# A change to a kernel

A Trainium2 kernel in raw Bass for eight cores. Each change is traced through the code before it is run; then its result is given, and at the end why.

## The inputs

From the reference program:

~~~python
D_MODEL = 2048
BATCH = 2
SEQ = 4096
DEPTH = 1
CHUNK = 64
N_MEM = 256
EPS = 1e-6
NEG = -1e30
MLA_HEADS = 8
MLA_NOPE = 128
MLA_ROPE = 64
MLA_V = 128
MLA_QLORA = 512
MLA_KVLORA = 256
MLA_WIDTH = MLA_HEADS * MLA_V
ROPE_THETA = 10000.0
QUERY_BLOCK = 128
SWA_HEADS = 8
SWA_KV_HEADS = 2
SWA_HEAD_DIM = 64
SWA_WIDTH = SWA_HEADS * SWA_HEAD_DIM
SWA_KV_WIDTH = SWA_KV_HEADS * SWA_HEAD_DIM
WINDOW = 128
WINDOW_CHUNKS = WINDOW // CHUNK
SWA_BLOCK = 128
MEM_HEADS = 4
MEM_HEAD_DIM = 128
MEM_WIDTH = MEM_HEADS * MEM_HEAD_DIM
MIX_WIDTH = MLA_WIDTH + SWA_WIDTH + MEM_WIDTH
N_BUCKETS = 32
MAX_DISTANCE = 128
IN_SIZES = (
    MLA_QLORA,
    MLA_KVLORA,
    MLA_ROPE,
    MLA_WIDTH,
    SWA_WIDTH,
    SWA_KV_WIDTH,
    SWA_KV_WIDTH,
    SWA_WIDTH,
    MEM_WIDTH,
    MEM_WIDTH,
)
IN_WIDTH = 4160
kernel_name = "hybrid_mla_swa_sink_memory_block"
def setup_inputs(seed: int = 0) -> dict:
    key = jax.random.key(seed)
    ks = jax.random.split(key, 16)
    f32 = jnp.float32
    def nrm(k, shape, scale):
        return jax.random.normal(k, shape, f32) * scale
    def gain(k, shape):
        return 1.0 + 0.05 * jax.random.normal(k, shape, f32)
    return {
        "x": jax.random.normal(ks[0], (BATCH, SEQ, D_MODEL), f32),
        "mem": jax.random.normal(ks[1], (BATCH, N_MEM, D_MODEL), f32),
        "norm_in": gain(ks[2], (DEPTH, D_MODEL)),
        "w_in": nrm(ks[3], (DEPTH, D_MODEL, IN_WIDTH), D_MODEL ** -0.5),
        "norm_q": gain(ks[4], (DEPTH, MLA_QLORA)),
        "norm_kv": gain(ks[5], (DEPTH, MLA_KVLORA)),
        "w_uq": nrm(ks[6], (DEPTH, MLA_QLORA, MLA_HEADS * (MLA_NOPE + MLA_ROPE)), MLA_QLORA ** -0.5),
        "w_ukv": nrm(ks[7], (DEPTH, MLA_KVLORA, MLA_HEADS * (MLA_NOPE + MLA_V)), MLA_KVLORA ** -0.5),
        "attn_sinks": nrm(ks[8], (DEPTH, SWA_HEADS), 0.5),
        "rel_bias": nrm(ks[9], (N_BUCKETS, SWA_HEADS), 0.5),
        "norm_mem": gain(ks[10], (DEPTH, D_MODEL)),
        "w_mem_kv": nrm(ks[11], (DEPTH, D_MODEL, 2 * MEM_WIDTH), D_MODEL ** -0.5),
        "w_out": nrm(ks[12], (DEPTH, MIX_WIDTH, D_MODEL), MIX_WIDTH ** -0.5),
        "norm_final": gain(ks[13], (D_MODEL,)),
    }
~~~

## The kernel

This version passes the check below. Parts that the changes do not touch are left out, as marked.

~~~python
import contextlib
import numpy as np
import concourse.bass as bass
import concourse.mybir as mybir
from concourse.bass_utils import run_bass_kernel_spmd
F32 = mybir.dt.float32
BF16 = mybir.dt.bfloat16
I32 = mybir.dt.int32
AF = mybir.ActivationFunctionType
ALU = mybir.AluOpType
D = 2048
S = 4096
NB = 2
KB = 1024
SB0 = 16512
SBMAX = 229376
EPS = 1e-6
BIG = 30000.0
MLA_SCALE = 192.0 ** -0.5
MEM_SCALE = 128.0 ** -0.5
C_CQ, C_CKV, C_KPE, C_ZMLA, C_QSWA, C_KSWA, C_VSWA, C_ZSWA, C_QMEM, C_ZMEM = (
    0, 512, 768, 832, 1856, 2368, 2496, 2624, 3136, 3648)
ROLES = ((0, 1344), (1344, 1088), (2432, 896), (3328, 768))
ROLE_OF = (0, 3, 1, 2)
ROLE_AT = (1, 0, 2, 3)
NMAX = 11
SHORT = 30.0
PIN_X, PIN_W, PIN_E, PIN_GV, PIN_O = 0, 32768, 49152, 51200, 51360
def split4(t0, n):
    out = []
    while n > 0:
        k = min(4, n)
        out.append((t0, k))
        t0 += k
        n -= k
    return out
def tiles_of(role):
    t0, n = ROLES[role]
    s = t0 // 128
    return s, (t0 + n + 127) // 128 - s
def units_of(role):
    s, n = tiles_of(role)
    own = split4(s, n) if n != 9 else [(s, 4), (s + 4, 3), (s + 7, 2)]
    rest = split4(0, s)
    if rest:
        rest = [rest[-1]] + rest[:-1]
    return own, rest
TUNE = [(64, 200, 60, 1.7, .12, .5, 202, False), (48, 140, 40, 1.0, .12, .16, 204, False),
        (32, 200, 40, 2.5, .12, .16, 196, False), (48, 200, 60, 1.4, .2, .35, 196, True)]
class Stub:
    def __getitem__(self, k):
        return self
    def rearrange(self, *a, **k):
        return self
    def unsqueeze(self, *a):
        return self
    def to_broadcast(self, *a):
        return self
STUB = Stub()
def bisect_in(l, x):
    k = len(l)
    while k and l[k - 1] > x:
        k -= 1
    l.insert(k, x)
class Buf:
    __slots__ = ("t", "size", "first", "last", "off", "parts", "init", "name", "left", "pin")
class Part:
    __slots__ = ("buf", "w", "r", "bank", "rq", "lw", "lr", "old")
# ... lines 69 to 71 left out
class Prog:
    ENG = ("pe", "act", "dve", "pool", "sp")
    CE = ("pe", "act", "dve", "pool")
    LAT = {"pe": 0.3, "act": 0.2, "dve": 0.2, "pool": 0.25}
    def __init__(self, nc, sems, plan, tag, DB, pins):
        self.pins = pins
        self.nc = nc
        self.sem = sems
        self.plan = plan
        self.tag = tag
        self.DB = DB
        self.all = []
        self.bufs = []
        self.banks = []
    def buf(self, name, shape, dtype, pin=None):
# ... lines 87 to 89 left out
        b.size = (int(np.prod(shape[1:])) * (2 if dtype == BF16 else 4) + 31) // 32 * 32
        b.first = b.last = None
        b.parts = []
        b.init = None
# ... lines 94 to 96 left out
        else:
            b.off = self.plan["off"][len(self.bufs)]
            b.t = self.pins.get(pin)
        if b.t is None:
            b.t = self.nc.alloc_sbuf_tensor_at("%s_%s_%d" % (name, self.tag, len(self.bufs)), list(shape), dtype,
# ... lines 102 to 106 left out
    def part(self, buf, bank=None):
        p = Part()
        p.buf = buf
        p.w, p.r = [], []
        p.bank = bank
        p.rq = None
        p.old = False
        p.lw, p.lr = None, []
        if buf is not None:
            buf.parts.append(p)
        return p
    def new(self, name, shape, dtype, pin=None):
        b = self.buf(name, shape, dtype, pin)
        return b.t, self.part(b)
    def bank(self, n):
        v = len(self.banks)
        if n == 2 and v % 2:
            self.banks.append(None)
            v += 1
        for i in range(n):
            self.banks.append([self.part(None, v + i), n, v])
        return v
    def bpart(self, v):
        return self.banks[v][0]
    def dbk(self, v):
        return STUB if self.plan is None else self.DB[self.plan["bank"][v] // 2]
    def pf(self, v, c0, c1, p0=0, p1=128):
        if self.plan is None:
            return STUB
        b = self.plan["bank"][v]
        o = (b % 2) * 512
        return self.DB[b // 2][p0:p1, o + c0:o + c1]
    def op(self, eng, fn, reads=(), writes=(), cost=0.0, what="", glue=False, prio=0, rows=None):
        o = Op()
        o.i = len(self.all)
        o.eng = {eng: (fn, cost)} if isinstance(eng, str) else eng
        o.reads, o.writes = list(reads), list(writes)
# ... lines 144 to 149 left out
        o.prio = o.i + prio
        self.all.append(o)
        return o
    def dma(self, q, out_ap, in_ap, reads=(), writes=(), mb=1.0, out=False, what="", prio=0):
        o = self.op(q, lambda e: e.dma_start(out=out_ap, in_=in_ap), reads, writes, 0.4 if q == "sp" else 0.6, what,
                    prio=prio)
        o.mb = mb
        o.out = out
        o.load = not reads
    def graph(self):
        for o in self.all:
            o.succ = []
            o.npred = 0
            o.est = {e: 0.0 for e in o.eng}
            o.start = None
        for o in self.all:
            pred = {}
            def add(j):
                pred[j.i] = j
# ... lines 169 to 191 left out
    def schedule(self, limit, pewin, look, lload):
        self.graph()
        n = len(self.all)
        free = {e: 8.0 for e in self.ENG}
        ready = {e: set() for e in self.ENG}
        fifo = {e: [o for o in self.all if o.load and e in o.eng] for e in self.ENG}
        pes = [o for o in self.all if "pe" in o.eng]
        pehead = 0
        bankers = [o for o in self.all if o.banks]
        bankp = 0
        qfree = {"sp": 8.0, "pool": 8.0}
# ... lines 203 to 206 left out
        left = {}
        for o in self.all:
            for v in o.banks:
                left[v] = left.get(v, 0) + 1
        phys = {}
        bfree = [0.0] * 8
# ... lines 213 to 216 left out
        def room(add, when, lim):
            when = max(when, popped)
            if live + add <= lim:
                return when
            need = live + add - lim
            for t, size in gone:
                need -= size
                if need <= 0:
                    return max(when, t)
            return None
        def find(v, when):
# ... lines 228 to 242 left out
            return best
        for o in self.all:
            if o.npred == 0:
                for e in o.eng:
                    ready[e].add(o)
        count = 0
        while count < n:
# ... lines 250 to 254 left out
            mark = pes[pehead].i if pehead < len(pes) else n
            while bankp < len(bankers) and all(v in phys for v in bankers[bankp].banks):
                bankp += 1
            firstb = bankers[bankp].i if bankp < len(bankers) else n
            best = None
            for e in self.ENG:
                cand = []
                for o in ready[e]:
# ... lines 263 to 276 left out
                    if len(o.eng) > 1 and any(max(free[x], o.est[x]) + o.eng[x][1] < fin - 0.01 for x in o.eng):
                        continue
                    add = sum(b.size for b in o.bufs if b.first is None)
                    if add:
                        lim = limit - (0 if o.i <= head else min(24576, 6144 + 256 * (o.i - head)) if o.load else 4096 if o.i < mark + 40 else 8192)
                        if o.load:
                            for q in fifo:
                                for x in fifo[q]:
                                    if x.i >= o.i:
                                        break
                                    lim -= sum(b.size for b in x.bufs if b.first is None)
                        s = room(add, s, lim)
                        if s is None:
# ... lines 290 to 344 left out
            for b in o.bufs:
                b.last = max(b.last or 0.0, o.end)
                if b.left == 0:
                    bisect_in(gone, (b.last, b.size))
            while gone and gone[0][0] <= s:
                popped = gone[0][0]
# ... lines 351 to 362 left out
            if e == "pe":
                nxt = [x for x in self.all[o.i + 1:o.i + 12] if x.glue]
                glued = nxt[0] if o.what == "front" and not o.glue and nxt else None
            for j in o.succ:
                for x in j.est:
                    lat = self.LAT.get(e, 0.0) if x != e else (0.0 if e == "pe" else 0.07)
                    j.est[x] = max(j.est[x], o.end + lat)
                j.npred -= 1
                if j.npred == 0:
                    for x in j.eng:
                        ready[x].add(j)
        order = sorted(range(n), key=lambda i: (self.all[i].start, i))
        bank = {}
        for v in phys:
            for i in range(self.banks[v][1]):
                bank[v + i] = phys[v] + i
        span = max(o.end for o in self.all)
        return dict(order=order, bank=bank, eng=[next(iter(o.eng)) for o in self.all], span=span)
    def layout(self, plan, limit):
        pos = {i: k for k, i in enumerate(plan["order"])}
        first, last = {}, {}
        ids = {id(b): k for k, b in enumerate(self.bufs)}
        for o in self.all:
            for b in o.bufs:
                k = ids[id(b)]
                first[k] = min(first.get(k, 1 << 30), pos[o.i])
                last[k] = max(last.get(k, -1), pos[o.i])
        todo = sorted(first)
        size = [b.size for b in self.bufs]
        best = None
        orders = (lambda i: -size[i] * (last[i] - first[i] + 50), lambda i: (-size[i], first[i]),
                  lambda i: -(last[i] - first[i]), lambda i: (first[i], -size[i]),
                  lambda i: -size[i] * (last[i] - first[i] + 500), lambda i: -size[i] * size[i] * (last[i] - first[i] + 20))
        rnd = np.random.RandomState(7)
        for _ in range(16):
            w = {i: rnd.uniform(0.6, 1.4) * size[i] * (last[i] - first[i] + 100) for i in todo}
            orders += (lambda i, w=w: -w[i],)
        for key in orders:
# ... lines 401 to 407 left out
            for i in sorted((i for i in todo if i not in place), key=key):
                hit = sorted((place[j], place[j] + size[j]) for j in done if first[j] <= last[i] and first[i] <= last[j])
                at = 0
                for lo, hi in hit:
# ... lines 412 to 419 left out
        if best[0] <= limit:
            best = (best[0], self.spread(best[1], first, last, limit))
        plan["off"] = [best[1].get(i, 0) for i in range(len(self.bufs))]
        plan["top"] = best[0]
        return best[0] <= limit
    def spread(self, place, first, last, limit):
        ids = sorted(first)
        b = [self.bufs[i] for i in ids]
        at, size = np.array([place[i] for i in ids]), np.array([x.size for x in b])
        fi, la = np.array([first[i] for i in ids]), np.array([last[i] for i in ids])
        t0, t1 = np.array([x.first for x in b]), np.array([x.last for x in b])
        for _ in range(2):
            for k in sorted(range(len(ids)), key=lambda k: t0[k]):
# ... lines 433 to 448 left out
    def finish(self):
        plan = self.plan
        self.ops = {e: [] for e in self.ENG}
        self.cnt = {e: 0 for e in self.CE}
        self.known = {e: {} for e in self.ENG}
        self.dq = {"sp": 0, "pool": 0}
        self.dcnt = {}
        self.outs = {}
        real = [self.part(None, i) for i in range(8)]
        opened = []
        rows = None
        for i in plan["order"]:
            o = self.all[i]
            e = plan["eng"][i]
            fn = o.eng[e][0]
            reads = [p if p.bank is None else real[plan["bank"][p.bank]] for p in o.reads]
            writes = [p if p.bank is None else real[plan["bank"][p.bank]] for p in o.writes]
            for p in reads + writes:
                b = p.buf
                if b is None or b.init is not None:
                    continue
                ev = ({}, {})
                for x in opened:
                    if x.off < b.off + b.size and b.off < x.off + x.size:
                        for q in x.parts:
                            for d, l in zip(ev, (q.w, q.r)):
                                for k, v in l:
                                    d[k] = max(d.get(k, 0), v)
                b.init = True
                opened.append(b)
                for q in b.parts:
                    q.w, q.r, q.old = list(ev[0].items()), list(ev[1].items()), True
            wl = self._waits(e, reads, writes)
            if e == "pool" and o.mb is None:
                if (o.rows or (None, None)) != (rows or (None, None)) and self.known[e].get(e, 0) < self.cnt[e]:
                    self.known[e][e] = self.cnt[e]
                    wl = [w for w in wl if w[0] != e] + [(e, self.cnt[e])]
                rows = o.rows
            if o.mb is None:
                self.cnt[e] += 1
                ev = (e, self.cnt[e])
                key = e
            else:
                j = self.dq[e] % len(self.sem["q" + e])
                self.dq[e] += 1
                key = ("q" + e, j)
                was = self.dcnt.get(key, 0)
                if was and self.known[e].get(key, 0) < was:
                    self.known[e][key] = was
                    wl.append((key, was))
                self.dcnt[key] = was + 16
                ev = (key, was + 16)
                if o.out:
                    self.outs[key] = was + 16
            self.ops[e].append((wl, fn, key, o.eng[e][1] if o.mb is None else o.mb, o.what))
            for p in reads:
                if p.bank is not None:
                    p.rq = e
                p.r = [x for x in p.r if x[0] != ev[0]] + [ev]
            for p in writes:
                p.w, p.r, p.rq, p.old = [ev], [], None, False
    def _waits(self, eng, reads, writes):
        need = {}
        def add(l):
            for k, v in l:
                if v > need.get(k, 0):
                    need[k] = v
        for p in reads:
            add(p.w)
            if p.bank is not None and p.rq is not None and p.rq != eng:
                add(p.r)
        for p in writes:
            add(x for x in p.w if x[0] != eng or eng == "pool" or p.bank is not None or p.old)
            add(p.r)
        kn = self.known[eng]
        wl = []
        for k, v in need.items():
            if (eng == "pe" and k == "pe") or kn.get(k, 0) >= v:
                continue
            kn[k] = v
            wl.append((k, v))
        return wl
    def semof(self, k):
        return self.sem[k] if isinstance(k, str) else self.sem[k[0]][k[1]]
    def replay(self, eng, handle, a, b):
        for wl, fn, sig, _, _ in self.ops[eng][a:b]:
            for k, v in wl:
                handle.wait_ge(self.semof(k), v)
            fn(handle).then_inc(self.semof(sig), 16 if isinstance(sig, tuple) else 1)
        if eng == "sp" and b is None:
            for k, v in self.outs.items():
                handle.wait_ge(self.semof(k), v)
class Banks:
    def __init__(self, P):
        self.P = P
    def __getitem__(self, v):
        return self.P.bpart(v)
class Role:
    def __init__(self, P, role, dr):
        self.P = P
        self.role = role
        self.dr = dr
        self.s, self.n = tiles_of(role)
        self.NT = ROLES[role][1]
        self.own, self.rest = units_of(role)
        self.units = self.own + self.rest
        self.no = len(self.own)
        self.T = [k * 128 for _, k in self.units]
        a, e = ROLES[role][0], sum(ROLES[role])
        self.qo = [max(0, a - 128 * t) for t, _ in self.own]
        self.TQ = [min(128 * (t + k), e) - max(128 * t, a) for t, k in self.own]
        self.O0 = [sum(self.TQ[:u]) for u in range(self.no)]
        self.xoff = [2048 * sum(self.T[:u]) for u in range(len(self.units))]
        self.PS = Banks(P)
        self.later = []
    def ps1(self):
        return self.P.bank(1)
    def ps2(self):
        return self.P.bank(2)
    def rel(self, *bs):
        pass
    def pf(self, b, c0, c1, p0=0, p1=128):
        return self.P.pf(b, c0, c1, p0, p1)
    def pair(self, b, T):
        return self.P.dbk(b)[:, :].rearrange("p (a b) -> p a b", b=512)[:, :, 0:T]
    def act(self, func, out, in_, reads, writes, n, **kw):
        self.P.op("act", lambda e: e.activation(out=out, in_=in_, func=func, **kw), reads, writes, 0.19 + n / 1200.0)
    def tt(self, op, out, a, b, reads, writes, n, fast=False, pool=False, rows=None):
        fn = lambda e: e.tensor_tensor(out=out, in0=a, in1=b, op=op)
        eng = {"dve": (fn, (n / (2 if fast else 1) + 151) / 960.0)}
        if pool:
            eng["pool"] = (fn, n * 2.4 / 960 + 0.1)
        if pool == "only":
            del eng["dve"]
        self.P.op(eng, fn, reads, writes, rows=rows)
    def stt(self, out, a, sc, b, op0, op1, reads, writes, n):
        self.P.op("dve", lambda e: e.scalar_tensor_tensor(out=out, in0=a, scalar=sc, in1=b, op0=op0, op1=op1),
                  reads, writes, (n + 151) / 960.0)
    def cp(self, out, in_, reads, writes, n, eng="dve"):
        d = {"dve": (lambda e: e.tensor_copy(out=out, in_=in_), (n + 151) / 960.0),
             "act": (lambda e: e.activation(out=out, in_=in_, func=AF.Copy), 0.19 + n / 1200.0)}
        if eng != "both":
            d = {eng: d[eng]}
        self.P.op(d, None, reads, writes)
    def gain(self, out, in_, g, reads, writes, n, pool=True):
        fn = lambda e: e.tensor_scalar(out=out, in0=in_, scalar1=g, scalar2=None, op0=ALU.mult)
        d = {"dve": (fn, (n / 2 + 151) / 960.0),
             "act": (lambda e: e.activation(out=out, in_=in_, func=AF.Copy, scale=g), 0.29 + n / 1200.0)}
        if pool:
            d["pool"] = (fn, n * 3.2 / 960 + 0.1)
        self.P.op(d, None, reads + [self.gvp], writes)
    def mm(self, lst, reads, writes, what="", glue=False):
        def fn(e):
            for out, l, r, s0, s1, _ in lst:
                ins = e.matmul(out, lhsT=l, rhs=r, start=s0, stop=s1, skip_group_check=True)
            return ins
        c = sum(max(x[5], 60) / 2350.0 + 0.0025 for x in lst)
        self.P.op("pe", fn, reads, writes, c, what, bool(glue))
        return c
    def soon(self, k, fn):
        self.later.append([k, fn])
    def job_done(self):
        for x in self.later:
            x[0] -= 1
        while self.later and min(x[0] for x in self.later) <= 0:
            i = next(i for i, x in enumerate(self.later) if x[0] <= 0)
            self.later.pop(i)[1]()
    def flush(self):
        while self.later:
            self.later.pop(0)[1]()
    def merge(self, streams):
# ... lines 620 to 622 left out
        while any(live):
# ... lines 624 to 638 left out
            else:
                if not any(live):
                    break
                idle += 1
                assert idle < 50, "streams wait for each other"
                self.job_done()
    def load_rest(self, u, q0, q1):
        T = self.T[u]
        t, parts = self.x[u]
        src = self.dr["xu"][self.xoff[u] + q0 * 512 * T:self.xoff[u] + q1 * 512 * T]
        ws = [parts[k] for k in range(len(parts)) if q0 * len(parts) <= k * 4 < q1 * len(parts)]
        self.P.dma("pool", t[:, 4 * q0:4 * q1, :].rearrange("p (q k) t -> p q (k t)", k=4),
                   src.rearrange("(q p c) -> p q c", p=128, c=4 * T), writes=ws,
                   mb=(q1 - q0) * T / 512.0, what="x")
    def load_own(self, u, q):
        T = self.T[u]
        pin = PIN_X + q * 8192 if u == 0 else None
        t, p = self.P.new("xs", [128, 4, T], F32, pin)
        o = self.xoff[u] + q * 512 * T
        self.P.dma("pool" if u < 2 else "sp", t[:, :, :].rearrange("p k t -> p (k t)"),
                   self.dr["xu"][o:o + 512 * T].rearrange("(p c) -> p c", c=4 * T),
                   [self.ready[-1][1]] if u > 1 else [], [p], mb=T / 512.0, what="xs")
        self.xs[u, q] = (t, p)
    def scale_own(self, u, q):
        st, sp = self.xs[u, q]
        x, parts = self.x[u]
        for k in range(4):
            kc = 4 * q + k
            self.gain(x[:, kc, :], st[:, k, :], self.g_in[:, kc:kc + 1], [sp], [parts[q]], self.T[u])
    def new_x(self, u, nparts):
        b = self.P.buf("x", [128, 16, self.T[u]], BF16)
        self.x[u] = (b.t, [self.P.part(b) for _ in range(nparts)])
    def xa(self, u, kc):
        return self.x[u][0][:, kc, :]
    def xp(self, u):
        return self.x[u][1]
    def square(self, key, q, src, sp, T):
        P = self.P
        st, stp = P.new("sq", [128, 4, T], BF16)
        self.act(AF.Square, st[:, :, :], src, [sp], [stp], 4 * T)
        if q == 0:
            self.qt[key] = (st, stp)
            return
        qt, qp = self.qt[key]
        self.tt(ALU.add, qt[:, :, :], qt[:, :, :], st[:, :, :], [qp, stp], [qp], 4 * T, True, q < 3)
        if q == 3:
            self.tt(ALU.add, qt[:, 0:2, :], qt[:, 0:2, :], qt[:, 2:4, :], [qp], [qp], 2 * T, True)
    def stat(self, key, T):
        P = self.P
# ... lines 688 to 703 left out
    def group(self, u, c0, b, t0=0, t1=None):
        t1 = self.T[u] if t1 is None else t1
        w, wp = self.wkv[u >= self.no]
        return self.mm([(self.pf(b, 0, t1 - t0), w[:, kc, c0:c0 + 128], self.xa(u, kc)[:, t0:t1], kc == 0,
                         kc == 15, t1 - t0) for kc in range(16)], wp[0:4] + self.xp(u), [self.PS[b]], "kv")
    def latent_a(self, u, p):
        T = self.T[u]
        P = self.P
        s2, s2p = P.new("sq2", [128, 2, T], BF16)
        self.act(AF.Square, s2[:, :, :], self.pair(p, T), [self.PS[p], self.PS[p + 1]], [s2p], 2 * T)
        return s2, s2p
    def latent_b(self, u, p, s2, s2p):
        T = self.T[u]
        P = self.P
# ... lines 718 to 733 left out
    def kpe(self, us):
        P = self.P
# ... lines 736 to 752 left out
        bx, by = P.buf("kpx", [128, Tm], BF16), P.buf("kpy", [128, Tm], BF16)
        u_, w_, x_, y_ = bu.t, bw.t, bx.t, by.t
        up, wp, xp, yp = ([P.part(z) for _ in us] for z in (bu, bw, bx, by))
# ... lines 756 to 776 left out
    def swa_kv(self, u, t0, at):
        b = self.ps1()
        b2 = self.ps1()
        yield self.group(u, 256, b, t0)
        yield self.group(u, 384, b2, t0)
        self.swa_put(u, b, b2, t0, at)
    def swa_put(self, u, b, b2, t0, at):
        P = self.P
        T = self.T[u] - t0
# ... lines 786 to 789 left out
        def tr():
            b = self.ps1()
            n = T // 128
            self.mm([(self.pf(b, i * 128, i * 128 + 128), v_[:, i * 128:i * 128 + 128], self.idb, True, True, 128)
                     for i in range(n)], [vp, self.idbp], [self.PS[b]], "tr")
            self.cp(self.vv[:, at // 128:at // 128 + n, :], self.pf(b, 0, T).rearrange("p (a b) -> p a b", b=128),
                    [self.PS[b]], [self.vvp], T)
            self.rel(b)
        self.soon(1, tr)
    def fetch(self, u):
        if u < self.no:
            self.new_x(u, 4)
            for q in range(4):
                self.load_own(u, q)
        else:
            self.new_x(u, 2)
            self.load_rest(u, 0, 2)
            self.load_rest(u, 2, 4)
    def unit(self, u):
        for q in range(4):
            if u < self.no:
                self.scale_own(u, q)
                self.square(u, q, self.xs[u, q][0][:, :, :], self.xs[u, q][1], self.T[u])
            else:
                x, parts = self.x[u]
                self.square(u, q, x[:, 4 * q:4 * q + 4, :], parts[q // 2], self.T[u])
    def load_w(self):
        if not self.todo:
            return
        kind, c = self.todo.pop(0)
        if kind in ("mk", "mv"):
            src = self.dr["wmk"][c + (4 if kind == "mv" else 0)]
        else:
            src = self.dr["wti"][{"cq": 0, "zA": 4, "zS": 12, "zM": 16, "qs": 20, "qm": 24}[kind] + c]
        w, wp = self.P.new("w", [128, 16, 128], BF16)
        self.P.dma("pool", w[:, :, :].rearrange("p a b -> p (a b)"), src, writes=[wp], what="w")
        self.ready.append((w, wp))
    def proj(self, w, wp, u, what):
        b = self.ps1()
        T, q = self.TQ[u], self.qo[u]
        c = self.mm([(self.pf(b, 0, T), w[:, kc, :], self.xa(u, kc)[:, q:q + T], kc == 0, kc == 15, T) for kc in range(16)],
                    [wp] + self.xp(u), [self.PS[b]], what)
        return b, c
    def cq_norm(self, u):
        P = self.P
# ... lines 835 to 850 left out
    def own_stream(self):
        P = self.P
# ... lines 853 to 900 left out
                    def tr(c=c, v_=v_, vp=vp):
                        b = self.ps1()
                        self.mm([(self.pf(b, i * 128, i * 128 + 128), v_[:, i * 128:i * 128 + 128], self.idb, True, True,
                                  128) for i in range(2)], [vp, self.idbp], [self.PS[b]], "tr")
                        self.cp(self.vmem[0][:, :, c * 128:c * 128 + 128],
                                self.pf(b, 0, 256).rearrange("p (a b) -> p a b", b=128), [self.PS[b]], [self.vmem[1]],
                                256)
                        self.rel(b)
                        if c == 3:
                            self.mem_ready = True
# ... lines 911 to 938 left out
    def gate_of(self, kind, c):
        if kind == "zA":
            p = c // 2
            if p not in self.gA:
                b = self.P.buf("gA", [128, 2, self.NT], BF16)
                self.gA[p] = (b.t, [self.P.part(b) for _ in range(self.no)])
            t, ps = self.gA[p]
            return t[:, c % 2, :], ps
        t, ps = self.gM if kind == "zM" else self.gS
        return t[:, c, :], ps
    def gate_z(self, kind, c, u, z, zp):
        P = self.P
        T = self.TQ[u]
# ... lines 952 to 955 left out
        t, ps = self.gate_of(kind, c)
# ... lines 957 to 962 left out
    def over(self, o, l, T, dst, gp, split):
        P = self.P
        r, rp = P.new("rin", [128, T], F32)
        self.act(AF.Ln, r[:, :], self.pf(l, 0, T), [self.PS[l]], [rp], T)
        self.rel(l)
        self.act(AF.Exp, r[:, :], r[:, :], [rp], [rp], T, scale=-1.0)
        o_, ra = self.pf(o, 0, T), r[:, :]
        if split:
            o_, ra = [x.rearrange("p (a b) -> p a b", b=split) for x in (o_, ra)]
        self.tt(ALU.mult, dst, o_, ra, [self.PS[o], rp], [gp], T)
        self.rel(o)
    def mem_stream(self):
        P = self.P
# ... lines 976 to 980 left out
        for hd in range(4):
            for u in range(self.no):
                T = self.TQ[u]
# ... lines 984 to 997 left out
    def mem_b(self, hd, u, pm, pp, s_, sp):
        T = self.TQ[u]
        l, o = self.ps1(), self.ps1()
        c = self.mm([(self.pf(l, 0, T), self.ones, s_[:, :], True, True, T)] +
                    [(self.pf(o, 0, T), self.vmem[0][:, m, hd * 128:hd * 128 + 128], pm[:, m, :], m == 0, m == 1, T)
                     for m in range(2)], [self.onesp, sp, pp, self.vmem[1]], [self.PS[l], self.PS[o]], "memB")
        t, ps = self.gM
        self.over(o, l, T, t[:, hd, self.O0[u]:self.O0[u] + T], ps[u], 0)
        return c
    def swa_stream(self):
        P = self.P
# ... lines 1009 to 1062 left out
        t, ps = self.gS
# ... lines 1064 to 1066 left out
    def load_up(self):
        P = self.P
        self.wukv = P.new("wukv", [128, 2, 2048], BF16)
        P.dma("pool", self.wukv[0][:, :, :].rearrange("p a b -> p (a b)"), self.dr["wukv"][:, :], writes=[self.wukv[1]],
              mb=2, what="wukv")
        self.wuq = P.new("wuq", [128, 4, 1536], BF16)
        P.dma("pool", self.wuq[0][:, :, :].rearrange("p a b -> p (a b)"), self.dr["wuq"][:, :], writes=[self.wuq[1]],
              mb=3, what="wuq")
        self.csq = P.new("csq", [128, 2, self.NT], F32)
        P.dma("sp", self.csq[0][:, :, :].rearrange("p a b -> p (a b)"),
              self.dr["csq"][0:256 * self.NT].rearrange("(p c) -> p c", c=2 * self.NT), writes=[self.csq[1]], what="csq")
    def up_jobs(self, p):
        P = self.P
# ... lines 1080 to 1090 left out
        def qn(u):
            T = self.TQ[u]
            cq, cqp = self.cqT[u]
            k = self.ps2()
            c = self.mm([(self.pf(k + h, 0, T), wq[:, kc, p * 384 + h * 128:p * 384 + h * 128 + 128], cq[:, kc, :], kc == 0,
                          kc == 3, T) for h in range(2) for kc in range(4)], [wqp, cqp], [self.PS[k], self.PS[k + 1]], "qn")
            self.cp(self.Q[p][0][:, :, self.O0[u]:self.O0[u] + T], self.pair(k, T), [self.PS[k], self.PS[k + 1]],
                    [self.Q[p][1][u]], 2 * T, "both")
            self.rel(k, k + 1)
            return c
        def qp(u):
            T = self.TQ[u]
# ... lines 1103 to 1118 left out
        def kg(u):
            T = self.T[u]
            kv, kvp = self.kvn[u]
            k = self.ps2()
            c = self.mm([(self.pf(k + h, 0, T), wk[:, kc, p * 512 + h * 128:p * 512 + h * 128 + 128], kv[:, kc, :], kc == 0,
                          kc == 1, T) for h in range(2) for kc in range(2)], [wkp, kvp], [self.PS[k], self.PS[k + 1]], "kg")
            o = sum(self.T[:u])
            self.cp(self.KV[p][0][:, :, o:o + T], self.pair(k, T), [self.PS[k], self.PS[k + 1]], [self.KV[p][1][u]], 2 * T,
                    "both")
            self.rel(k, k + 1)
            return c
        def vg(u):
            T = self.T[u]
# ... lines 1132 to 1152 left out
        tiles = []
# ... lines 1154 to 1183 left out
    def attention(self):
        P = self.P
        steps = []
        for p in range(4):
            for b in range(self.no):
                st = self.steps_of(b)
                for i, (ps, cols, whole) in enumerate(st):
                    steps.append(dict(p=p, b=b, ps=ps, cols=cols, whole=whole, first=(i == 0), last=(i == len(st) - 1)))
        per = len(steps) // 4
        n_ = len(steps)
        jobs = []
        DLY = 3
# ... lines 1196 to 1221 left out
    def front(self, st, flip):
        P = self.P
# ... lines 1224 to 1231 left out
        for u, tile, o, c0, w, _ in st["ps"]:
            o_ = sum(self.T[:u])
            kcol = slice(tile * 128, tile * 128 + 128)
            lc = tile * 128 - o_
# ... lines 1236 to 1256 left out
        for u, tile, o, c0, w, dg in st["ps"]:
# ... lines 1258 to 1262 left out
    def sums(self, st):
        P = self.P
        key = (st["p"], st["b"])
        W = self.TQ[st["b"]]
        pb, pbp = st["pb"]
        lv = self.tree.setdefault(key, [[], []])
        if key not in self.acc:
# ... lines 1270 to 1272 left out
        def first(x, xp, y, yp, w):
            self.tt(ALU.add, a[:, :, 0:w], x[:, :, 0:w], y[:, :, 0:w], [xp, yp], [ap], 2 * w)
            used[0] = True
        def add(x, xp, lo, w, c0):
            self.tt(ALU.add, a[:, :, c0:c0 + w], a[:, :, c0:c0 + w], x[:, :, lo:lo + w], [xp, ap], [ap], 2 * w)
        def whole(x, xp):
            if used[0] and held:
                add(*held.pop(0), 0, cols, 0)
            elif len(held) == 2:
                first(*held.pop(0), *held.pop(0), cols)
            held.append((x, xp))
        def piece(x, xp, lo, w, c0):
            if used[0]:
                return add(x, xp, lo, w, c0)
            used[0] = True
            h, hp = held.pop(0)
            self.tt(ALU.add, a[:, :, c0:c0 + w], h[:, :, c0:c0 + w], x[:, :, lo:lo + w], [hp, xp], [ap], 2 * w)
            for l, r in ((0, c0), (c0 + w, W)):
                if r > l:
                    self.cp(a[:, :, l:r], h[:, :, l:r], [hp], [ap], 2 * (r - l))
        def rest():
            for l in (1, 0):
                for x, xp in lv[l]:
                    whole(x, xp)
                lv[l] = []
# ... lines 1298 to 1325 left out
        else:
            w_ = self.wcols.get(key, W)
            if w_ > W or not (used[0] or held):
                cols = w_
                rest()
                fold(w_)
            for u, tile, o, c0, w, _ in st["ps"]:
                if not used[0] and not held:
                    assert c0 == 0 and w == W
                    self.cp(a[:, :, 0:w], pb[:, :, o:o + w], [pbp], [ap], 2 * w)
                    used[0] = True
                else:
                    piece(pb, pbp, o, w, c0)
        if st["last"]:
            cols = self.wcols.get(key, W)
            rest()
            fold(cols)
# ... lines 1343 to 1356 left out
    def back(self, st):
        P = self.P
# ... lines 1359 to 1365 left out
        for i, (u, tile, o, c0, w, _) in enumerate(st["ps"]):
            for h in range(2):
                lst.append((self.pf(ob + h, c0, c0 + w), V[:, tile, h * 128:h * 128 + 128], pb[:, h, o:o + w],
                            st["first"] and i == 0, st["last"] and i == len(st["ps"]) - 1, w))
        rd = list(dict.fromkeys(Vp[x[0]] for x in st["ps"])) + [pbp]
        self.mm(lst, rd, [self.PS[ob], self.PS[ob + 1]], "back")
        if st["last"]:
            W = self.TQ[bq]
# ... lines 1374 to 1377 left out
    def close(self, p, bq):
        P = self.P
        W = self.TQ[bq]
        h, hp = self.accb.pop((p, bq))
        k = self.ps2()
        self.mm([(self.pf(k + i, 0, W), self.ones, h[:, i, :], True, True, W) for i in range(2)], [self.onesp, hp],
                [self.PS[k], self.PS[k + 1]], "sum")
        r, rp = P.new("rim", [128, 2, W], F32)
        self.act(AF.Ln, r[:, :, :], self.pair(k, W), [self.PS[k], self.PS[k + 1]], [rp], 2 * W)
        self.act(AF.Exp, r[:, :, :], r[:, :, :], [rp], [rp], 2 * W, scale=-1.0)
        t, ps = self.gA[p]
# ... lines 1389 to 1391 left out
    def load_out(self, i):
        P = self.P
        self.wo.append(P.new("wo", [128, 16, 512], BF16))
        P.dma("pool", self.wo[i][0][:, :, :].rearrange("p a b -> p (a b)"), self.dr["wo"][i], writes=[self.wo[i][1]],
              mb=4, what="wo")
    def load_xo(self, t):
        P = self.P
        if t < len(self.tiles):
            k = self.tiles[t]
            half = k * 128 + 64 == self.NT
            b = P.buf("xo", [128, D // 2 if half else D], F32)
            self.xo[t] = (b.t, [P.part(b) for _ in range(2 if half else 4)])
            src = self.dr["xo"][k]
            P.dma("sp", b.t[:, :], src[0:64, :].rearrange("p (a b) -> (p a) b", a=2) if half else src,
                  writes=self.xo[t][1], mb=.5 if half else 1.0, what="xo")
    def load_fin(self):
        P = self.P
        self.gfin = P.new("gfin", [128, D], F32)
        P.dma("sp", self.gfin[0][:, :], self.dr["gfin"][:, :], writes=[self.gfin[1]], what="gfin")
    def output(self):
        P = self.P
# ... lines 1413 to 1421 left out
        for i, t in enumerate(self.tiles):
            self.load_xo(i + 3)
            x, xp = xo[i]
            last = i == len(self.tiles) - 1
            us = [u for u in range(self.no) if self.O0[u] < t * 128 + 128 and t * 128 < self.O0[u] + self.TQ[u]]
            gates = [r[1][u] for r in rows for u in us]
            if t * 128 + 64 == self.NT:
                self.half_out(t, x, xp, rows, list(dict.fromkeys(gates)))
                continue
            sv, svp = P.new("sv", [128, 8], F32)
            ts = slice(t * 128, t * 128 + 128)
            for ci in range(4):
                b = self.ps1()
                cs = slice(ci * 512, ci * 512 + 512)
                w, wp = self.wo[ci]
                self.mm([(self.pf(b, 0, 512), rows[kc][0][:, ts], w[:, kc, :], kc == 0, kc == 15, 512) for kc in range(16)],
                        [wp] + list(dict.fromkeys(gates)), [self.PS[b]], "out")
                self.tt(ALU.add, x[:, cs], self.pf(b, 0, 512), x[:, cs], [self.PS[b], xp[ci]], [xp[ci]], 512)
                jk, jp = P.new("junk", [128, 512], F32)
                self.act(AF.Square, jk[:, :], x[:, cs], [xp[ci]], [jp, svp], 512, accum_out=sv[:, ci:ci + 1])
                if last:
                    self.tt(ALU.mult, x[:, cs], x[:, cs], gf[:, cs], [xp[ci], gfp], [xp[ci]], 512)
            P.op("dve", lambda e, sv=sv: e.tensor_reduce(out=sv[:, 4:5], in_=sv[:, 0:4], op=ALU.add,
                                                         axis=mybir.AxisListType.X), [svp], [svp], 0.2)
            self.act(AF.Ln, sv[:, 5:6], sv[:, 4:5], [svp], [svp], 1, bias=EPS, scale=1.0 / D)
            self.act(AF.Exp, sv[:, 6:7], sv[:, 5:6], [svp], [svp], 1, scale=-0.5)
            for k in range(4 if last else 2):
                w = 512 if last else 1024
                cs = slice(k * w, k * w + w)
                ps = xp[k:k + 1] if last else xp[2 * k:2 * k + 2]
                if last:
                    o, op = P.new("xl", [128, w], F32)
                    self.gain(o[:, :], x[:, cs], sv[:, 6:7], ps + [svp], [op], w, False)
                else:
                    o, op = x[:, cs], ps
                    self.stt(x[:, cs], x[:, cs], sv[:, 6:7], gf[:, cs], ALU.mult, ALU.mult, ps + [svp, gfp], ps, w)
                P.dma("sp", self.dr["out"][ts, cs], o[:, :] if last else o, reads=[op] if last else ps, mb=w / 2048.0, out=True,
                      what="out")
    def half_out(self, t, x, xp, rows, gates):
        P = self.P
        gf, gfp = self.gfin
        ts = slice(t * 128, t * 128 + 64)
        sv, svp = P.new("sv", [128, 8], F32)
        for ci in range(2):
            b = self.ps1()
            lst = []
            for kc in range(16):
                for h in range(2):
                    lst.append((self.pf(b, 0, 512, 64 * h, 64 * h + 64), rows[kc][0][:, ts], self.wo[ci + 2 * h][0][:, kc, :],
                                kc == 0, kc == 15, 256))
            self.mm(lst, [self.wo[ci][1], self.wo[ci + 2][1]] + gates, [self.PS[b]], "out")
            cs = slice(ci * 512, ci * 512 + 512)
            self.tt(ALU.add, x[:, cs], self.pf(b, 0, 512), x[:, cs], [self.PS[b], xp[ci]], [xp[ci]], 512)
            jk, jp = P.new("junk", [128, 512], F32)
# ... lines 1476 to 1491 left out
    def head(self):
        P = self.P
        T = self.T[0]
# ... lines 1495 to 1497 left out
        be = P.buf("wpe", [128, 16, 64], BF16, PIN_E)
# ... lines 1499 to 1537 left out
    def rest_weights(self):
        P = self.P
        bw = P.buf("wkr", [128, 16, 512], BF16)
        be = P.buf("wpr", [128, 16, 64], BF16)
        wp = [P.part(bw) for _ in range(4)] + [P.part(be)]
        w, parts = self.wkv[0]
        for kc in range(16):
            self.gain(bw.t[:, kc, :], w[:, kc, :], self.g_in[:, kc:kc + 1], [parts[kc // 4]], [wp[kc // 4]], 512)
        self.tt(ALU.mult, be.t[:, :, :], self.wpe[0][:, :, :], self.g_in.unsqueeze(2).to_broadcast([128, 16, 64]),
                [parts[4], self.gvp], [wp[4]], 1024, False, True)
        self.wkv.append((bw.t, wp))
        self.wpe.append(be.t)
    def kv_stream(self):
# ... lines 1551 to 1555 left out
        for u in range(1, nu):
            own = u < self.no
            T = self.T[u]
# ... lines 1559 to 1580 left out
            if own:
                self.swa_put(u, bs[2], bs[3], 0, 128 * (self.s > 0) + sum(self.T[:u]))
            elif u == self.no:
                yield from self.swa_kv(u, T - 128, 0)
# ... lines 1585 to 1595 left out
    def first_jobs(self):
        while not (self.kv_end and self.up_ready):
            yield None
        for j in self.up_jobs(0):
            yield j()
    def run(self):
        P = self.P
# ... lines 1603 to 1606 left out
        self.kpi = 0
        n = (self.NT + 127) // 128
        self.tiles = list(range(n)) if self.NT % 128 == 0 else list(range(n - 3)) + [n - 1, n - 3, n - 2]
        self.own_done = self.mem_ready = self.mem_done = self.qs_ready = self.swa_done = self.pred = False
        self.kv_end = self.own_end = self.up_ready = False
# ... lines 1612 to 1620 left out
        for k, c, us in self.order:
            if (k, c) not in self.todo:
                self.todo.append((k, c))
        self.left = {x: sum(len(us) for k, c, us in self.order if (k, c) == x) for x in self.todo}
        self.wt, self.first = {}, 0
        self.ready = []
        self.xs, self.xo = {}, {}
        self.head()
        kv = self.kv_stream()
        to = 28 * self.NT / 512.0 * 3.45 + 14
        tk = 10.0 * sum(self.T[self.no:]) / 512.0
        f, m, w = TUNE[self.role][3:6]
        self.merge([[kv, max(0.15, f * tk / to)], [self.own_stream(), 1.0], [self.mem_stream(), m],
# ... lines 1634 to 1637 left out
    def memory(self):
        P = self.P
        self.xm, self.xmp = P.new("xm", [128, 16, 256], BF16)
        for q in range(4):
            st, sp = P.new("xms", [128, 4, 256], F32)
            P.dma("sp", st[:, :, :].rearrange("p a b -> p (a b)"), self.dr["xm"][:, q * 1024:q * 1024 + 1024], [self.gate0], [sp],
                  mb=.5, what="xm")
            for k in range(4):
                kc = 4 * q + k
                self.gain(self.xm[:, kc, :], st[:, k, :], self.g_mem[:, kc:kc + 1], [sp], [self.xmp], 256)
            self.square("m", q, st[:, :, :], sp, 256)
    def consts(self):
        P = self.P
# ... lines 1651 to 1663 left out
        self.cp(hf[:, :], hi[:, :], [hip], [hfp], 512)
        self.tt(ALU.mult, hf[:, :], hf[:, :], hm[:, :], [hfp, hmp], [hfp], 512)
        self.snk, self.snkp = P.new("snk", [4, 512], BF16)
        self.tt(ALU.subtract, sk[:, :], sk[:, :], hf[:, :], [skp, hfp], [skp], 512)
        self.cp(self.snk[:, :], sk[:, :], [skp], [self.snkp], 512)
def build():
    nc = bass.Bass("TRN2", target_bir_lowering=False)
    es = contextlib.ExitStack()
    def din(name, shape, dtype=F32):
        return nc.dram_tensor(name, list(shape), dtype, kind="ExternalInput").ap()
    dr = {
        "xu": din("xu", [S * D]), "xm": din("xm", [128, 4096]), "idn": din("idn", [128, 128]),
        "xo": din("xo", [NMAX, 128, D]), "csk": din("csk", [5 * 131072]), "csq": din("csq", [256 * 128 * NMAX]),
        "wkv": din("wkv", [1048576 + 131072]), "wti": din("wti", [28, 128, 2048]), "wmk": din("wmk", [8, 128, 2048]),
        "wuq": din("wuq", [128, 4 * 1536]), "wukv": din("wukv", [128, 2 * 2048]), "wo": din("wo", [4, 128, 16 * 512]),
        "gv": din("gv", [128, 38]), "gfin": din("gfin", [128, D]), "swab": din("swab", [128, 2048]),
        "sinkr": din("sinkr", [4, 512]), "hm": din("hm", [4, 512]), "sel": din("sel", [4, 128]),
    }
    role_d = din("role", [1, 2], I32)
    dr["out"] = nc.dram_tensor("out", [128 * NMAX, D], F32, kind="ExternalOutput").ap()
    DB = [es.enter_context(nc.psum_tensor("psd%d" % i, [128, 1024], F32)) for i in range(4)]
    sems = {e: es.enter_context(nc.semaphore("sem_" + e)) for e in Prog.CE}
    for q in ("sp", "pool"):
        sems["q" + q] = [es.enter_context(nc.semaphore("d%s%d" % (q, i))) for i in range(24)]
    progs, pins = [], {}
    for role in range(4):
        plan = None
        for limit in range(TUNE[role][6], 172, -2):
            P = Prog(nc, sems, None, "r%d" % role, DB, pins)
            Role(P, role, dr).run()
            plan = P.schedule(limit * KB, *TUNE[role][0:3])
            if plan is not None and P.layout(plan, SBMAX - SB0):
                break
        assert plan["top"] <= SBMAX - SB0
        PLANS.append((role, limit, plan["top"], plan["span"]))
        P = Prog(nc, sems, plan, "r%d" % role, DB, pins)
        Role(P, role, dr).run()
        P.finish()
        progs.append(P)
    PROGS[:] = progs
    blk = es.enter_context(nc.Block())
    for P in progs:
        for e, k in FIRST.items():
            assert [o[4] for o in P.ops[e][:k]] == [o[4] for o in progs[0].ops[e][:k]] and not any(o[0] for o in P.ops[e][:k])
    def body(e, eng):
        n = FIRST.get(eng, 0)
        at = e.alloc_register("at_" + eng)
        e.reg_load(at, role_d[0:1, 0:1])
        progs[0].replay(eng, e, 0, n)
        with e.If_lt(at, 2):
            with e.If_eq(at, 0):
                progs[ROLE_AT[0]].replay(eng, e, n, None)
            with e.Else():
                progs[ROLE_AT[1]].replay(eng, e, n, None)
        with e.Else():
            with e.If_eq(at, 2):
                progs[ROLE_AT[2]].replay(eng, e, n, None)
            with e.Else():
                progs[ROLE_AT[3]].replay(eng, e, n, None)
    @blk.sync
    def _(e):
        body(e, "sp")
    @blk.gpsimd
    def _(e):
        body(e, "pool")
    @blk.scalar
    def _(e):
        body(e, "act")
    @blk.vector
    def _(e):
        body(e, "dve")
    @blk.tensor
    def _(e):
        body(e, "pe")
    es.close()
    return nc
FIRST = {"sp": 1, "pool": 10}
PLANS = []
PROGS = []
def _t5_bucket(rel):
    nb = 16
    max_exact = 8
    bucket = np.where(rel > 0, nb, 0)
    n = np.abs(rel)
    nf = np.maximum(n, 1).astype(np.float32)
    large = max_exact + (np.log(nf / max_exact) / np.log(128 / max_exact) * (nb - max_exact)).astype(np.int32)
    large = np.minimum(large, nb - 1)
    return bucket + np.where(n < max_exact, n, large)
_NC_CACHE = {}
def _tile_rows(w):
    return w.reshape(w.shape[0] // 128, 128, w.shape[1]).transpose(1, 0, 2)
def _prepare(x, mem, norm_in, w_in, norm_q, norm_kv, w_uq, w_ukv, attn_sinks, rel_bias,
# ... lines 1756 to 1794 left out
    bias = rb[_t5_bucket(rel)]
    dq = (kj[None, :] // 64) - (qi[:, None] // 64)
    valid = (dq >= 0) & (dq <= 2)
    bias = np.where(valid[:, :, None], bias, f32(-BIG))
    swab = ca(bias.transpose(1, 2, 0).reshape(2, 128, 8, 128).transpose(1, 0, 2, 3)).reshape(128, 2048)
# ... lines 1800 to 1812 left out
    for core in range(8):
# ... lines 1814 to 1821 left out
        for t0, k in own + rest:
            tok = np.arange(t0 * 128, (t0 + k) * 128)
            toks.append(tok)
            T = k * 128
# ... lines 1826 to 1830 left out
        for i in range(0, len(toks), 2):
            us = toks[i:i + 2]
            T = max(len(t) for t in us)
# ... lines 1834 to 1845 left out
        in_maps.append({
            "xu": xu, "xm": xm, "idn": np.eye(128, dtype=f32), "xo": xo, "csk": csk, "csq": csq,
            "wkv": wkv, "wti": wti, "wmk": wmk, "wuq": wuq, "wukv": wukv, "wo": wo, "gv": gvv, "gfin": gfin,
            "swab": swab, "sinkr": sinkr, "hm": hm, "sel": sel, "role": np.array([[ROLE_AT.index(role), 0]], np.int32),
        })
        meta.append((b, own_tok))
    return in_maps, meta
def kernel(x, mem, norm_in, w_in, norm_q, norm_kv, w_uq, w_ukv, attn_sinks, rel_bias,
           norm_mem, w_mem_kv, w_out, norm_final):
    in_maps, meta = _prepare(x, mem, norm_in, w_in, norm_q, norm_kv, w_uq, w_ukv, attn_sinks, rel_bias,
                             norm_mem, w_mem_kv, w_out, norm_final)
    if "nc" not in _NC_CACHE:
        _NC_CACHE["nc"] = build()
    res = run_bass_kernel_spmd(_NC_CACHE["nc"], in_maps, core_ids=list(range(8)))
    out = np.zeros((NB, S, D), np.float32)
    for core in range(8):
        b, own_tok = meta[core]
        out[b, own_tok] = res.results[core]["out"][:len(own_tok)]
    return out
~~~

## The check

Each version is built for the chip and then run in the instruction-level simulator with its race detector on. The run must end, and the outputs must be finite and agree with the reference within bounds. A version can fail by a data race, a semaphore race, a deadlock, NaN or inf, wrong values, a read of memory that it has not written, or a refusal by the build. The simulator fills memory that was never written with NaN and refuses most reads of bytes that still belong to an earlier tile.

## Change 1, to the kernel above

~~~diff
--- before.py
+++ after.py
@@ -22,8 +22,9 @@
     0, 512, 768, 832, 1856, 2368, 2496, 2624, 3136, 3648)
 ROLES = ((0, 1344), (1344, 1088), (2432, 896), (3328, 768))
 ROLE_OF = (0, 3, 1, 2)
-ROLE_AT = (1, 0, 2, 3)
+ROLE_AT = (3, 0, 2, 1)
 NMAX = 11
+NOUT = 24
 SHORT = 30.0
 PIN_X, PIN_W, PIN_E, PIN_GV, PIN_O = 0, 32768, 49152, 51200, 51360
 def split4(t0, n):
@@ -489,11 +490,12 @@
                 ev = (e, self.cnt[e])
                 key = e
             else:
-                j = self.dq[e] % len(self.sem["q" + e])
-                self.dq[e] += 1
-                key = ("q" + e, j)
+                key = ("out", 0)
+                if not o.out:
+                    key = ("q" + e, self.dq[e] % len(self.sem["q" + e]))
+                    self.dq[e] += 1
                 was = self.dcnt.get(key, 0)
-                if was and self.known[e].get(key, 0) < was:
+                if was and not o.out and self.known[e].get(key, 0) < was:
                     self.known[e][key] = was
                     wl.append((key, was))
                 self.dcnt[key] = was + 16
@@ -535,9 +537,6 @@
             for k, v in wl:
                 handle.wait_ge(self.semof(k), v)
             fn(handle).then_inc(self.semof(sig), 16 if isinstance(sig, tuple) else 1)
-        if eng == "sp" and b is None:
-            for k, v in self.outs.items():
-                handle.wait_ge(self.semof(k), v)
 class Banks:
     def __init__(self, P):
         self.P = P
@@ -1445,10 +1444,11 @@
                                                          axis=mybir.AxisListType.X), [svp], [svp], 0.2)
             self.act(AF.Ln, sv[:, 5:6], sv[:, 4:5], [svp], [svp], 1, bias=EPS, scale=1.0 / D)
             self.act(AF.Exp, sv[:, 6:7], sv[:, 5:6], [svp], [svp], 1, scale=-0.5)
-            for k in range(4 if last else 2):
-                w = 512 if last else 1024
+            four = sum(k * 128 + 64 != self.NT for k in self.tiles[i:]) <= NOUT // 2 - len(self.tiles)
+            for k in range(4 if four else 2):
+                w = 512 if four else 1024
                 cs = slice(k * w, k * w + w)
-                ps = xp[k:k + 1] if last else xp[2 * k:2 * k + 2]
+                ps = xp[k:k + 1] if four else xp[2 * k:2 * k + 2]
                 if last:
                     o, op = P.new("xl", [128, w], F32)
                     self.gain(o[:, :], x[:, cs], sv[:, 6:7], ps + [svp], [op], w, False)
@@ -1685,6 +1685,7 @@
     sems = {e: es.enter_context(nc.semaphore("sem_" + e)) for e in Prog.CE}
     for q in ("sp", "pool"):
         sems["q" + q] = [es.enter_context(nc.semaphore("d%s%d" % (q, i))) for i in range(24)]
+    sems["out"] = [es.enter_context(nc.semaphore("outs"))]
     progs, pins = [], {}
     for role in range(4):
         plan = None
@@ -1720,6 +1721,9 @@
                 progs[ROLE_AT[2]].replay(eng, e, n, None)
             with e.Else():
                 progs[ROLE_AT[3]].replay(eng, e, n, None)
+        if eng == "sp":
+            assert all(P.outs == {("out", 0): 16 * NOUT} for P in progs)
+            e.wait_ge(sems["out"][0], 16 * NOUT)
     @blk.sync
     def _(e):
         body(e, "sp")
~~~

### Trace

1. The hunks in order.
   - `ROLE_AT` becomes `(3, 0, 2, 1)`, and `NOUT = 24` is new.
   - `finish`: an output DMA takes the key `("out", 0)`, does not advance `dq`, and skips the wait on the key's previous value.
   - `replay`: the per-key closing waits on sp are removed.
   - `output`: `four` replaces `last` in choosing four 512-column or two 1024-column pieces of `x`.
   - `build`: one semaphore `outs` is added. After the role branch sp asserts `outs == {("out", 0): 384}` and waits for 384.

2. `ROLE_AT`. Question: does each core still run its own program? `_prepare` hands over `ROLE_AT.index(role)`: role 3 gives 0, role 0 gives 1, role 2 gives 2, role 1 gives 3. `body` replays `progs[ROLE_AT[0]]` for 0, and so on through 3. The two are inverses of each other. The shared prefix comes from `progs[0]` and is asserted alike and wait-free across roles. It holds 1 sp op and 10 pool ops. Closed.

3. `four` counts full tiles from `i` onward and compares that count with `12 - len(tiles)`.
   - Role 0 (NT 1344): 11 tiles, 10 full and one half. The bound is 1, so nine tiles give 2 DMAs and the last gives 4: 22 plus the half tile.
   - Role 1 (1088): 9 tiles, 8 full. The bound is 3: 5·2 + 3·4 = 22 plus the half tile.
   - Role 2 (896): 7 full. The bound is 5: 2·2 + 5·4 = 24.
   - Role 3 (768): 6 full. The bound is 6: 6·4 = 24.
   
   The half tile's stores are in left-out lines of `half_out`. Two of them make all four roles 24, which the arithmetic is evidently built around, so the assert plausibly holds.

4. Operands with `four` true and `last` false. `w` is 512, `cs` is `k*512 : k*512+512`, and `ps = xp[k:k+1]`. The `stt` reads and writes exactly that slice, and the DMA reads `ps`. A full tile has four parts, so indices 0 to 3 exist. On the last tile `four` is always true (1 ≤ 1, 3, 5, 6), so `xl` is still `[128, 512]`. The output columns 0 to 2047 are covered once. Closed.

5. The closing wait. `semof(("out", 0))` resolves to `sems["out"][0]`, since the key is a tuple. Each DMA adds 16, so 24 of them end at 384. The Trainium skill's DMA page says only the full count tells that all data landed, and 384 is the full total of the run. Semaphores number 4 + 48 + 1 = 53, against the 256 on the core, of which some are reserved. No hang, and the end of the run is covered.

6. Intermediate waits on the new key. Question: does anything wait for a value below the total? In `finish` an output DMA gets `ev = (key, was + 16)`, and every part it reads records it: `p.r = [x for x in p.r if x[0] != ev[0]] + [ev]`. When a later buffer is first touched, the loop `if x.off < b.off + b.size and b.off < x.off + x.size` copies the `r` lists of every earlier overlapping buffer into the new one. `_waits` then adds `p.r` for a write. So any buffer placed on a retired `xo` waits on `("out", 0)` at the running count of the last store of that `xo`, such as 32 when its two stores bring 16 and 32.

7. In the earlier code these events lay on 24 rotating semaphores. Reuse of one first waited for its previous value (`if was and self.known...`). A value on one of those semaphores could therefore come only from its own DMA. With `not o.out` in the condition, stores 1, 2, 3, ... all increment `outs` with no wait between them.

8. Does any buffer land on a retired `xo`? Sizes in role 0, in the output phase:
   - `wo`: 4·16 KiB = 64 KiB.
   - Gates: `gA` is 4·2·1344·2 = 21504 bytes. `gM` and `gS`, four 128-row chunks each by their use, add 10752 each. Together 43008 bytes, or 42 KiB.
   - `gfin`: 8 KiB.
   - These rows are live through most of the phase: 114 KiB of the (229376 − 16512)/1024 = 207.9 KiB, leaving about 94 KiB.
   - `xo`: ten at 8 KiB and one at 4 KiB, 84 KiB. `junk`: forty at 2 KiB, 80 KiB. `xl`: 8 KiB. Together 172 KiB before the half tile's own scratch.
   
   So about 78 KiB has to reuse space freed inside the phase. Tile i loads `xo[i+3]` and takes four junks, 16 KiB per trip. The free space runs out after a handful of trips.

9. Could all of that reuse fall on `junk`, whose events are on `act`? The exact offsets come from `layout` and `spread`, both partly left out, so the addresses cannot be named. First fit over non-overlapping lifetimes puts late `xo` tiles on early ones. A choice by earliest release reaches `xo[0]` and its neighbours as well. Avoiding every retired `xo` with 2 KiB and 8 KiB requests would be a coincidence, and nothing printed asks for it.

10. A trip by hand in role 0, supposing `xo[8]` or a junk at tile 5 lies on `xo[0]`. Tile 0's stores are counts 16 and 32. Tiles 1 to 4 bring `outs` to a nominal 160. The new buffer's first writer waits for `outs >= 32`. Before it passes, sp may already have issued stores 3 to 10, which hold no wait on stores 1 and 2. If store 2 is slow, increments from store 3 can bring the value to 32. The DMA page states that two DMAs in flight sharing one semaphore let such a wait pass early, and that completion is not FIFO per issuing engine.

11. Could an earlier order save it? If the waiter is sp's own load, queued before tile 1's stores, only stores 1 and 2 exist and 32 is exact. That covers a load placed immediately behind the store. It does not cover a junk written by `act`, nor a load several tiles later with more stores issued. Stores are gated on `stt` or `gain` results and hold no wait of their own on earlier stores. The consequence is a wait met by different increments; an overwrite of bytes still being stored is the data-side form of it.

12. Weighing. The role map, the counts, the column pieces and the final total of 384 hold. The riskiest access is the reuse of a stored `xo` buffer under the intermediate `outs` values. The space sum makes such reuse likely, but the placement is unseen. The forecast is an ambiguous semaphore wait, reported as a semaphore race. A refusal by the count assert is much less likely.

Verdict before the run: it fails with a semaphore race (chance of passing: 27 in 100).

### Result

The version failed with a semaphore race.

~~~text
SemaphoreRace: Activation (I-7190) waits for semaphore $152 outs >= 32, which can be met by SP (I-3263) (incremented it to 16), SP (I-3265) (incremented it to 32) and also by SP (I-3263) (incremented it to 16), SP (I-3265) (incremented it to 32), SP (I-3270) (incremented it to 48), SP (I-3272) (incremented it to 64), SP (I-3278) (incremented it to 96): on hardware the wait may pass after either.
~~~

## Trying a fix

Steps 6, 7 and 10 found it: Activation (I-7190) waits for `outs >= 32`, counted from SP I-3263 and I-3265, while I-3270, I-3272 and I-3278 hold no wait. The store following each waited count must itself wait for that count; chaining all stores would undo more.

~~~diff
--- before.py
+++ after.py
@@ -456,4 +456,5 @@
         self.dcnt = {}
         self.outs = {}
+        stores = []
         real = [self.part(None, i) for i in range(8)]
         opened = []
@@ -503,4 +504,5 @@
                 if o.out:
                     self.outs[key] = was + 16
+                    stores.append((key, was, wl))
             self.ops[e].append((wl, fn, key, o.eng[e][1] if o.mb is None else o.mb, o.what))
             for p in reads:
@@ -510,4 +512,8 @@
             for p in writes:
                 p.w, p.r, p.rq, p.old = [ev], [], None, False
+        asked = {w for e in self.ENG for o in self.ops[e] for w in o[0]}
+        for key, was, wl in stores:
+            if (key, was) in asked and (key, was) not in wl:
+                wl.append((key, was))
     def _waits(self, eng, reads, writes):
         need = {}
~~~

For every partial count some engine waits for, the next store on sp now starts after that count. Later stores follow it, so uncounted increments come after the counted ones. Added waits look only at earlier stores, so they should make no cycle; buffers, counts and the final 384 are unchanged. Residual risks are a half-tile store on another queue, in left-out lines, and a second fault hidden by the first. Both seem small. Chance of passing: 88 in 100.

The patched version passed the check.

The run confirms that waiting before the store after each awaited count satisfies the check; it was not run on a chip. The patch cures the fault and keeps the single semaphore and the 384, giving up the overlap of stores across those counts. The "hold no wait" written before the patch is too broad: stores still wait for the writes of their data, only not on `outs`. Load keys keep their wait on the previous use, so no other printed place needs mending.

## Why change 1 failed

Among DMAs that share one semaphore, as here, an increment that a wait did not count is harmless only when it is ordered after the wait, or after the increments that the wait counted. The Trainium skill's DMA page gives the hardware side: with two DMAs in flight on one semaphore, a wait can pass before the earlier one has landed. Before the change, `if was and self.known[e].get(key, 0) < was` gave that order on each of the 24 rotating semaphores. On a chip the Activation write could then overwrite bytes a store is still reading; not run.

The trace in hindsight. Steps 6, 7 and 10 decided it. The message confirms the reuse that steps 8 and 9 only argued from space, with the offsets in left-out lines; the waiter is on Activation, likely a `junk` write. The patched version keeps the assert and passes, which settles step 3's doubt: each role has 24 stores.

Step 7 holds in "A value on one of those semaphores could therefore come only from its own DMA": the 32 of a second use includes the first use's 16, but the wait on 16 came before the second DMA was issued, so only that DMA could bring the count from 16 to 32.

Step 8's recount holds: 64 + 42 + 8 = 114 KiB, and 84 + 80 + 8 = 172 KiB against about 94.

To carry over. When several DMAs are moved onto one semaphore and the wait between them is dropped, look for every wait below the final total, including those that later buffers inherit through reuse of the same bytes. Each such wait is sound only if every increment it does not count is ordered after the wait or after the increments that it counts.
